# A change to a kernel

A Trainium2 kernel in Tile for eight cores. Each change is traced through the code before it is run; then its result is given, and at the end why.

## The inputs

From the reference program:

~~~python
D_MODEL = 2048
BATCH = 1
SEQ = 512
DEPTH = 1
PLE_DIM = 256
HEAD_DIM = 128
ATTN_HEADS = 8
RET_HEADS = 8
ATTN_WIDTH = ATTN_HEADS * HEAD_DIM
RET_WIDTH = RET_HEADS * HEAD_DIM
MIX_WIDTH = ATTN_WIDTH + RET_WIDTH
IN_COLS = 3 * ATTN_WIDTH + 4 * RET_WIDTH
D_FF = -(-(8 * D_MODEL) // (3 * 256)) * 256
MOBA_BLOCK = 256
MOBA_TOPK = 3
MOBA_Q_CHUNK = 32
RET_CHUNK = 128
ROPE_THETA = 10000.0
RMS_EPS = 1e-6
NEG_INF = -1e30
kernel_name = "hymba_moba_retnet_hybrid_layer"
_drawn_inputs = setup_float32
def setup_float32(seed: int = 0) -> dict:
    key = jax.random.key(0)
    ks = jax.random.split(key, 20)
    f32 = jnp.float32
    nrm = lambda k, shape, fan: jax.random.normal(k, shape, f32) * (fan ** -0.5)
    gain = lambda k, shape: 1.0 + 0.05 * jax.random.normal(k, shape, f32)
    return {
        "x": jax.random.normal(ks[0], (BATCH, SEQ, D_MODEL), f32),
        "p": jax.random.normal(ks[1], (DEPTH, BATCH, SEQ, PLE_DIM), f32),
        "g_mix": gain(ks[2], (DEPTH, D_MODEL)),
        "w_in": nrm(ks[3], (DEPTH, D_MODEL, IN_COLS), D_MODEL),
        "q_norm": gain(ks[4], (DEPTH, HEAD_DIM)),
        "k_norm": gain(ks[5], (DEPTH, HEAD_DIM)),
        "g_ret": gain(ks[6], (DEPTH, RET_WIDTH)),
        "w_o": nrm(ks[7], (DEPTH, MIX_WIDTH, D_MODEL), MIX_WIDTH),
        "g_ffn": gain(ks[8], (DEPTH, D_MODEL)),
        "w_gate": nrm(ks[9], (DEPTH, D_MODEL, D_FF), D_MODEL),
        "w_up": nrm(ks[10], (DEPTH, D_MODEL, D_FF), D_MODEL),
        "w_down": nrm(ks[11], (DEPTH, D_FF, D_MODEL), D_FF),
        "g_ple": gain(ks[12], (DEPTH, D_MODEL)),
        "w_ple_gate": nrm(ks[13], (DEPTH, D_MODEL, D_MODEL), D_MODEL),
        "b_ple_gate": 0.01 * jax.random.normal(ks[14], (DEPTH, D_MODEL), f32),
        "w_ple_proj": nrm(ks[15], (DEPTH, PLE_DIM, D_MODEL), PLE_DIM),
    }
def setup_float32(seed=0):
    import zlib
    import numpy as np
    out = dict(_drawn_inputs(seed))
    spreads = {}
    factors = {'q_norm': 8.0, 'k_norm': 8.0, 'g_ret': 2.746, 'g_ple': 23.881, 'b_ple_gate': 200.0}
    for name, (base, spread) in spreads.items():
        noise = np.random.default_rng([zlib.crc32(name.encode()), seed]).standard_normal(out[name].shape)
        drawn = base * np.exp(spread * noise) if base else spread * noise
        out[name] = __import__('jax').numpy.asarray(drawn.astype(out[name].dtype))
    for name, factor in factors.items():
        out[name] = (out[name] * factor).astype(out[name].dtype)
    return out
def setup_inputs():
    return {k: jnp.asarray(v).astype(jnp.bfloat16) for k, v in setup_float32(0).items()}
~~~

## The kernel

This version passes the check below.

~~~python
import numpy as np
from concourse import bass, mybir
GROUPS = [list(range(8))]
ALL = ("core_a", "core_b", "hbm")
BF = mybir.dt.bfloat16
F32 = mybir.dt.float32
ACT = mybir.ActivationFunctionType
ALU = mybir.AluOpType
AXX = mybir.AxisListType.X
P = 128
NT = 4
EPS = 1e-6
NEG = -1e30
def input_shard_spec():
    return {
        "x": (None, None, ALL),
        "w_in": (None, None, ALL),
        "g_mix": (None, ALL),
        "w_o": (None, None, ALL),
        "w_gate": (None, None, ALL),
        "w_up": (None, None, ALL),
        "w_down": (None, ALL, None),
        "w_ple_gate": (None, None, ALL),
        "w_ple_proj": (None, None, ALL),
        "g_ffn": (None, ALL),
        "g_ple": (None, ALL),
        "b_ple_gate": (None, ALL),
        "g_ret": (None, ALL),
    }
def _rope_tables():
    pos = np.arange(512, dtype=np.float32)
    fa = np.power(np.float32(10000.0), -np.arange(0, 128, 2, dtype=np.float32) / np.float32(128))
    fr = np.power(np.float32(10000.0), -np.linspace(0.0, 1.0, 64, dtype=np.float32))
    out = []
    for f in (fa, fr):
        ang = (pos[:, None] * f[None, :].astype(np.float32)).astype(np.float32)
        out += [np.cos(ang), np.sin(ang)]
    tab = np.stack(out, axis=1).astype(np.float32)
    return np.ascontiguousarray(tab.reshape(NT, P, 4 * 64).transpose(1, 0, 2).reshape(P, -1))
def _consts():
    q = np.arange(P)
    mask = np.where(q[None, :] > q[:, None], np.float32(NEG), np.float32(0.0))
    h = np.arange(8, dtype=np.float32)
    lg = np.log(1.0 - np.power(2.0, -5.0 - h)).astype(np.float32)
    lg = np.broadcast_to(lg, (P, 8)).copy().view(np.uint16).view(mybir.dt.np(BF))
    return np.concatenate([np.concatenate([np.eye(P, dtype=np.float32), mask], axis=1).astype(mybir.dt.np(BF)), lg], axis=1)
def kernel(tc, ins, outs):
    nc = tc.nc
    v, s, pe, sp = nc.vector, nc.scalar, nc.tensor, nc.sync
    out = outs[0][0]
    x = ins["x"][0]
    rope_d = nc.inline_tensor(_rope_tables(), name="rope_tab")
    const_d = nc.inline_tensor(_consts(), name="const_tab")
    from contextlib import ExitStack
    with ExitStack() as es:
        wp = es.enter_context(tc.sbuf_pool(name="weights", bufs=1))
        wsh = es.enter_context(tc.sbuf_pool(name="wshared", bufs=16))
        cp = es.enter_context(tc.sbuf_pool(name="consts", bufs=1))
        w1 = es.enter_context(tc.sbuf_pool(name="work1", bufs=1))
        wk = es.enter_context(tc.sbuf_pool(name="work", bufs=2))
        bg = es.enter_context(tc.sbuf_pool(name="big", bufs=10))
        ps = es.enter_context(tc.psum_pool(name="psum", bufs=8))
        def big(shape, dt=BF):
            return bg.tile(shape, dt, name="big", tag="big")
        def bank(dt=F32):
            return ps.tile([P, 512 if dt == F32 else 1024], dt, name="bank", tag="bank")
        order = [[("x", 0), ("x", 1), ("z", 0), ("z", 1), ("x", 2), ("mix", 0)], [("z", 2), ("x1", 0), ("mix", 1)], [("x1", 1), ("z", 3), ("mix", 2)],
                 [("rs", 0)], [("x1", 2), ("x2", 0), ("mix", 3)], [("rs", 1)], [("x1", 3), ("o", 0), ("x2", 1)], [("rs", 2)],
                 [("o", 1), ("x2", 2)], [("aa", 0), ("aa", 1), ("xh", 0), ("xh", 1), ("o", 2), ("o", 3)]]
        opened = {}
        def open_next():
            if not order or order[0][0][0] == "rs":
                return
            dsts = [[big([P, 8, {"o": 256, "mix": 256, "aa": 128, "z": 128, "xh": 128 + 2 * t}.get(kind, 258)], F32 if kind == "z" else BF)
                     for _ in range(2 if (kind, t) == ("x", 2) else 1)] for kind, t in order[0]]
            cm = tc.collective(replica_groups=GROUPS, shared_outs=[d_[:] for dst in dsts for d_ in dst], sems=len(dsts))
            cc = cm.__enter__()
            for key, dst, sem in zip(order[0], dsts, cc.sems):
                opened[key] = [cm, cc, dst, sem, 0]
        def send(kind, t, *srcs):
            e = opened[kind, t]
            how = {"rearrange": "R p S f -> S p R f"} if kind in ("aa", "z") else {"repeat": "R p f -> S p R f"}
            e[4] = sum(e[1].remote_dma_broadcast_einops(d_[:], src, remote_sem=e[3], **how) for d_, src in zip(e[2], srcs))
        def recv(kind, t):
            cm, cc, dst, sem, inc = opened.pop((kind, t))
            cc.wait_inc(sem, inc, acquire=[d_[:] for d_ in dst])
            if not opened:
                cm.__exit__(None, None, None)
                order.pop(0)
                open_next()
            return dst if len(dst) > 1 else dst[0]
        def gather(kind, t, src):
            send(kind, t, src)
            return recv(kind, t)
        def reduce_scatter(t, dst, src):
            assert order.pop(0) == [("rs", t)]
            with tc.collective(replica_groups=GROUPS, shared_outs=[dst], shared_ins=[src], sems=1) as cc:
                (recv,) = cc.sems
                inc = cc.remote_dma_broadcast_einops(dst, src, remote_sem=recv, reduce="R p S n -> S p n", op=ALU.add)
                cc.wait_inc(recv, inc, acquire=[dst], acquire_for_writing=[src])
            open_next()
        xown = cp.tile([P, NT, 256], BF, name="xown")
        sp.dma_start(out=xown[:], in_=x.rearrange("(t p) c -> p t c", p=P))
        cst = cp.tile([P, 272], BF, name="cst")
        s.dma_start(out=cst[:], in_=const_d[:, :])
        gv = cp.tile([8, P], BF, name="gv")
        gvm = cp.tile([2, P], BF, name="gvm")
        sp.dma_start(out=gvm[:], in_=ins["g_mix"][0].rearrange("(k p) -> k p", p=P))
        warm_in = cp.tile([P, 1], F32, name="warm_in")
        v.memset(warm_in[:], 0.0)
        s.activation(warm_in[:], warm_in[:], ACT.Square)
        qkg = cp.tile([P, 2, P], BF, name="qkg")
        bple = cp.tile([P, 256], BF, name="bple")
        win = [wsh.tile([P, 7, P], BF, name="wsh", tag="wsh") for k in range(16)]
        wv = ins["w_in"][0].rearrange("(k p) (s c) -> k p s c", p=P, s=7)
        paced, win_dma = [], []
        SYNC = mybir.DependencyInfo(mybir.DependencyClass.Sync, mybir.DependencyReason.DATA)
        def load(dst, src, depth=5):
            i = sp.dma_start(out=dst, in_=src)
            i = getattr(i, "ins", i)
            if len(paced) >= depth:
                tc.add_manual_dep(i, paced[-depth].name, SYNC, reason="pace the bulk loads")
            paced.append(i)
            return i
        for k in range(16):
            win_dma.append(load(win[k][:], wv[k], 3 if k < 6 else 4))
            if k == 10:
                for r, n in enumerate(("g_ffn", "g_ple")):
                    sp.dma_start(out=gv[2 * r : 2 * r + 2, :], in_=ins[n][0].rearrange("(k p) -> k p", p=P))
                sp.dma_start(out=gv[4:5, :], in_=ins["g_ret"][:, :])
        rope = cp.tile([P, NT, 2, 2, 64], F32, name="rope")
        rope2 = rope[:].rearrange("p t a b f -> p (t a b f)")
        apid, vpid = s.partition_id(), v.partition_id()
        asend = {j: ((apid * 7 + j) & 7) * P for j in range(7)}
        vsend = {j: ((vpid * 7 + j) & 7) * P for j in (3, 4, 5, 6, 7)}
        arecv = {i: ((((apid + (i + 1)) >> 3) + i) & 7) * P for i in range(7)}
        vrecv = {i: ((((vpid + (i + 1)) >> 3) + i) & 7) * P for i in range(2)}
        wo = [wp.tile([P, 4, 256], BF, name=f"wo{i}") for i in range(4)]
        wgu = [wp.tile([P, 2, 704], BF, name=f"wgu{k}") for k in range(16)]
        decay = cp.tile([P, NT, P], F32, name="decay")
        def load_mid():
            i = load(rope2[:, 0:256], rope_d[:, 0:256], 4)
            tc.add_manual_dep(i, last_copy[0].name, SYNC, reason="these loads behind the first exchange of heads")
            sp.dma_start(out=qkg[:, 0, :], in_=ins["q_norm"][0].partition_broadcast(P))
            sp.dma_start(out=qkg[:, 1, :], in_=ins["k_norm"][0].partition_broadcast(P))
            wov = ins["w_o"][0].rearrange("(k p) c -> p k c", p=P)
            for i in range(4):
                load(wo[i][:], wov[:, 4 * i : 4 * i + 4, :], 4)
                if i == 1:
                    load(rope2[:, 256:512], rope_d[:, 256:512], 4)
            for a, n in enumerate(("w_gate", "w_up")):
                for k in range(16):
                    load(wgu[k][:, a, :], ins[n][0][k * P : (k + 1) * P, :], 4 + a)
            load(rope2[:, 512:1024], rope_d[:, 512:1024])
        wtl = [wp.tile([P, P], BF, name=f"wtl{k}") for k in range(16)]
        def build_tail(a):
            for k in range(16):
                nc.gpsimd.tensor_copy(wtl[k][:, 64 * a : 64 * a + 64], wgu[k][:, a, 640:704])
        rel = decay
        def build_rel():
            nc.gpsimd.iota(rel[:], [[-P, NT], [1, P]], base=P * (NT - 1), channel_multiplier=-1, allow_small_or_imprecise_dtypes=True)
            nc.gpsimd.affine_select(rel[:, NT - 1, :], rel[:, NT - 1, :], [[1, P]], ALU.is_ge, 1e6, base=0, channel_multiplier=-1)
        def build_decay():
            lg = cp.tile([P, 2], F32, name="lg")
            v.memset(lg[:, 1:2], -0.5 * float(np.log(128.0)))
            s.copy(lg[:, 0:1], cst[:, 256:272].bitcast(F32)[:, bass.ds(apid, 1)])
            s.activation(decay[:].rearrange("p a c -> p (a c)"), rel[:].rearrange("p a c -> p (a c)"), ACT.Exp, bias=lg[:, 1:2], scale=lg[:, 0:1])
        wd = {}
        wd5 = [wp.tile([P, 1024], BF, name=f"wd5_{g}") for g in range(2)]
        for g in range(2):
            nc.gpsimd.memset(wd5[g][64:128, :], 0.0)
        def load_late():
            for g in range(2):
                for k in range(6):
                    n = P if k < 5 else 64
                    w = wd5[g] if k == 5 else wsh.tile([P, 1024], BF, name="wsh", tag="wsh")
                    wd[k, g] = w
                    load(w[0:n, :], ins["w_down"][0][k * P : k * P + n, g * 1024 : (g + 1) * 1024])
            for i in range(4):
                w = wsh.tile([P, 4, 256], BF, name="wsh", tag="wsh")
                wpg.append(w)
                load(w[:], wpv[:, 4 * i : 4 * i + 4, :])
            load(bple[:], ins["b_ple_gate"][0].partition_broadcast(P))
            load(pin[:], ins["p"][0, 0].rearrange("(t p) c -> p t c", p=P))
            load(wpj[:], ins["w_ple_proj"][0].rearrange("(k p) c -> p k c", p=P))
        pin = cp.tile([P, NT, 256], BF, name="pin")
        wpj = wp.tile([P, 2, 256], BF, name="wpj")
        wpg = []
        wpv = ins["w_ple_gate"][0].rearrange("(k p) c -> p k c", p=P)
        idb = cst[:, 0:P]
        msk = cst[:, P : 2 * P]
        mcol = cp.tile([P, 1], BF, name="mcol")
        v.memset(mcol[:], 1.0 / 2048.0)
        onb = cp.tile([P, P], BF, name="onb")
        v.memset(onb[:], 1.0)
        gT = cp.tile([P, 7], F32, name="gT")
        gmix, gffn, gple, gret = gT[:, 0:2], gT[:, 2:4], gT[:, 4:6], gT[:, 6:7]
        def gains(lo, n, src):
            gp = bank(BF)
            pe.transpose(gp[:, 0:n], src[0:n, :], idb[0:n, 0:n])
            v.tensor_copy(gT[:, lo : lo + n], gp[:, 0:n])
        idf = cp.tile([P, P], F32, name="idf")
        ms = cp.tile([P, NT], F32, name="ms")
        rxs = cp.tile([P, NT], F32, name="rxs")
        rx = [rxs[:, i : i + 1] for i in range(NT)]
        hT = {}
        I32 = mybir.dt.int32
        def rsqrt(o, i, between=()):
            other = list(between)
            def gap():
                if other:
                    other.pop(0)()
            n = i.shape[1]
            h = wk.tile([P, 4], F32, name="nwh")
            y = wk.tile([P, 4], F32, name="nwy")
            y2 = wk.tile([P, 4], F32, name="nwz")
            hh, yy, zz = h[:, 0:n], y[:, 0:n], y2[:, 0:n]
            v.tensor_scalar(hh, i, EPS, -0.5, ALU.add, ALU.mult)
            gap()
            v.tensor_scalar(yy.bitcast(I32), hh.bitcast(I32), 1, -1, ALU.logical_shift_right, ALU.bitwise_xor)
            gap()
            v.tensor_scalar(yy.bitcast(I32), yy.bitcast(I32), float(0x9EF759E0), None, ALU.add)
            gap()
            for it in range(2):
                for c in range(n):
                    cc = slice(c, c + 1)
                    v.scalar_tensor_tensor(y2[:, cc], y[:, cc], h[:, cc], y[:, cc], ALU.mult, ALU.mult)
                gap()
                v.scalar_tensor_tensor(o if it == 1 else yy, zz, 1.5, yy, ALU.add, ALU.mult)
                if it == 0:
                    gap()
            while other:
                gap()
        def stage_x(t, after=None):
            pay = w1.tile([P, 258], BF, name=f"pay0_{t}")
            jk = wk.tile([P, 256], BF, name="jk0")
            tp = bank(BF)
            for b in range(2):
                pe.transpose(tp[:, b * P : (b + 1) * P], xown[:, t, b * P : (b + 1) * P], idb)
            if t == 0:
                gains(0, 2, gvm)
            s.activation(jk[:], xown[:, t, :], ACT.Square, scale=2048.0**-0.5, accum_out=ms[:, t : t + 1])
            for b in range(2):
                v.tensor_scalar(pay[:, b * P : (b + 1) * P], tp[:, b * P : (b + 1) * P], gmix[:, b : b + 1], None, ALU.mult)
            e = nc.gpsimd if after is not None else v
            i = e.tensor_copy(pay[:, 256:257], ms[:, t : t + 1])
            if after is not None:
                tc.add_manual_dep(getattr(i, "ins", i), after.name, SYNC, reason="this exchange behind the loads that come first")
            e.tensor_tensor(pay[:, 257:258], ms[:, t : t + 1], pay[:, 256:257], ALU.subtract)
            return pay
        def stat_x(m, t):
            for i in range(2):
                v.tensor_reduce(m[:, i : i + 1], hT[t + i][:, :, 256:258], mybir.AxisListType.XY, ALU.add)
        zall, zpay, last_copy = {}, {}, {}
        def own_slot(pf, start, j):
            at = pf[:, bass.ds(start, P)]
            return bass.AP(tensor=at.tensor, offset=at.offset, ap=[list(d) for d in at.ap], runtime_checks=at.runtime_checks,
                           dep_tracking_offset=pf[:, j * P : (j + 1) * P].offset)
        def stage_a(t):
            za, zb = bank(), bank()
            pay = big([P, 8, P], F32)
            zpay[t] = pay
            pf = pay[:].rearrange("p a b -> p (a b)")
            v.memset(own_slot(pf, vsend[7], 7), 0.0)
            for k in range(16):
                st, sp_ = k == 0, k == 15
                hk = hT[t][:, k // 2, (k % 2) * P : (k % 2 + 1) * P]
                pe.matmul(za[:, 0:512], hk, win[k][:, 0:4, :], start=st, stop=sp_)
                pe.matmul(zb[:, 0:384], hk, win[k][:, 4:7, :], start=st, stop=sp_)
                yield
            for j in (4, 0, 5, 1, 6, 2, 3):
                src = za[:, j * P : (j + 1) * P] if j < 4 else zb[:, (j - 4) * P : (j - 3) * P]
                if t == 0 and j > 2:
                    i = v.tensor_scalar(own_slot(pf, vsend[j], j), src, rx[t], None, ALU.mult)
                    last_copy[0] = getattr(i, "ins", i)
                else:
                    s.activation(own_slot(pf, asend[j], j), src, ACT.Copy, scale=rx[t])
            yield
            if t:
                send("z", t, pay[:])
            zall[t] = recv("z", t)
        qkT = [cp.tile([P, 4, P], BF, name=f"qkT{t}") for t in range(NT)]
        vv = [cp.tile([P, 2, P], BF, name=f"vv{t}") for t in range(NT)]
        mixall = {}
        def stage_b(t):
            z = zall[t][:].rearrange("p a b -> p (a b)")
            n = t + 1
            def sec(i, where=arecv):
                return z[:, bass.ds(where[i], P)]
            m2 = wk.tile([P, 2], F32, name="m2")
            jk = wk.tile([P, 2, P], BF, name="jk")
            za_s = w1.tile([P, 2, P], F32, name="za_s")
            za_r = w1.tile([P, 2, P], F32, name="za_r")
            ma_, mr_ = [w1.tile([P, 2, 2, 64], F32, name=f"mb{kind}") for kind in range(2)]
            zr_s = w1.tile([P, 2, P], F32, name="zr_s")
            for h in range(2):
                s.activation(jk[:, h, :], sec(h), ACT.Square, scale=128.0**-0.5, accum_out=m2[:, h : h + 1])
            s.copy(zr_s[:, 0, :], sec(3))
            s.copy(zr_s[:, 1, :], sec(4))
            s.copy(vv[t][:, 1, :], sec(5))
            s.copy(vv[t][:, 0, :], sec(2))
            zg = wk.tile([P, P], F32, name="zg")
            s.activation(zg[:], sec(6), ACT.Copy, scale=0.5)
            sl = wk.tile([P, P], F32, name="sl")
            s.activation(sl[:], zg[:], ACT.Tanh)
            qk = wk.tile([P, 4, P], BF, name="qk")
            def rope_steps(kind, z_, m_, dst, e):
                z4 = z_[:].rearrange("p h (a f) -> p (h a) f", a=2)
                m4 = m_[:].rearrange("p h a f -> p (h a) f")
                zz = z_[:].rearrange("p h (a f) -> p h a f", a=2)
                dd = dst.rearrange("p h (a f) -> p h a f", a=2)
                cos, sin = [rope[:, t, kind, i, :].unsqueeze(1).to_broadcast([P, 4, 64]) for i in range(2)]
                return [lambda: e.tensor_tensor(m4, z4, sin, ALU.mult), lambda: e.tensor_tensor(z4, z4, cos, ALU.mult),
                        lambda: e.tensor_tensor(dd[:, :, 0, :], zz[:, :, 0, :], m_[:, :, 1, :], ALU.subtract),
                        lambda: e.tensor_tensor(dd[:, :, 1, :], zz[:, :, 1, :], m_[:, :, 0, :], ALU.add)]
            steps = rope_steps(1, zr_s, mr_, qk[:, 2:4, :], nc.gpsimd)
            for step in steps[:3]:
                step()
            yield
            sqk = wk.tile([P, 2], F32, name="sqk")
            for h in range(2):
                v.tensor_tensor(za_s[:, h, :], sec(h, vrecv), qkg[:, h, :], ALU.mult)
            rsqrt(sqk[:], m2[:], rope_steps(0, za_s, ma_, za_r[:], v))
            for h in range(2):
                v.tensor_scalar(qk[:, h, :], za_r[:, h, :], sqk[:, h : h + 1], None, ALU.mult)
            rope_steps(1, zr_s, mr_, qk[:, 2:4, :], v)[3]()
            yield
            tp = bank(BF)
            for h in range(4):
                pe.transpose(tp[:, h * P : (h + 1) * P], qk[:, h, :], idb)
            v.tensor_copy(qkT[t][:].rearrange("p a b -> p (a b)"), tp[:, 0:512])
            yield
            R = bank()
            for j in range(n):
                pe.matmul(R[:, j * P : (j + 1) * P], qkT[j][:, 3, :], qkT[t][:, 2, :], start=True, stop=True)
            S = bank()
            for j in range(n):
                pe.matmul(S[:, j * P : (j + 1) * P], qkT[t][:, 0, :], qkT[j][:, 1, :], start=True, stop=j < t)
            pe.matmul(S[:, t * P : n * P], idb, msk, start=False, stop=True)
            nm = wk.tile([P, 2], F32, name="nm")
            v.tensor_reduce(nm[:, 0:1], S[:, 0 : n * P], AXX, ALU.max, negate=True)
            v.tensor_scalar(nm[:, 1:2], nm[:, 0:1], 128.0**-0.5, None, ALU.mult)
            pf = w1.tile([P, 512], F32, name="pf")
            l = wk.tile([P, 2], F32, name="l")
            s.activation(pf[:, 0 : n * P], S[:, 0 : n * P], ACT.Exp, bias=nm[:, 1:2],
                         scale=128.0**-0.5, accum_out=l[:, 0:1])
            pr = wk.tile([P, 512], BF, name="pr")
            v.tensor_tensor(pr[:, 0 : n * P], R[:, 0 : n * P],
                            decay[:, NT - n :, :].rearrange("p a b -> p (a b)"), ALU.mult)
            yield
            rr = bank()
            for j in range(n):
                pe.matmul(rr[:, 0:P], pr[:, j * P : (j + 1) * P], vv[j][:, 1, :], start=j == 0, stop=j == t)
            mr = wk.tile([P, 4], F32, name="mr")
            s.activation(jk[:, 0, :], rr[:, 0:P], ACT.Square, scale=128.0**-0.5, accum_out=mr[:, 0:1])
            v.reciprocal(l[:, 1:2], l[:, 0:1])
            pb = wk.tile([P, 512], BF, name="pb")
            v.tensor_scalar(pb[:, 0 : n * P], pf[:, 0 : n * P], l[:, 1:2], None, ALU.mult)
            yield
            pt = bank(BF)
            for j in range(n):
                pe.transpose(pt[:, j * P : (j + 1) * P], pb[:, j * P : (j + 1) * P], idb)
            pts = wk.tile([P, 512], BF, name="pts")
            s.copy(pts[:, 0 : n * P], pt[:, 0 : n * P])
            v.scalar_tensor_tensor(sl[:], sl[:], 1.0, zg[:], ALU.add, ALU.mult)
            rm = mr[:, 3:4]
            rsqrt(rm, mr[:, 0:1])
            ro = wk.tile([P, P], BF, name="ro")
            v.scalar_tensor_tensor(ro[:], rr[:, 0:P], rm, sl[:], ALU.mult, ALU.mult)
            yield
            aT = bank()
            for j in range(n):
                pe.matmul(aT[:, 0:P], vv[j][:, 0, :], pts[:, j * P : (j + 1) * P], start=j == 0, stop=j == t)
            rT = bank(BF)
            pe.transpose(rT[:, 0:P], ro[:], idb)
            mix = wk.tile([P, 2, P], BF, name="mix")
            v.tensor_copy(mix[:, 0, :], aT[:, 0:P])
            v.tensor_scalar(mix[:, 1, :], rT[:, 0:P], gret, None, ALU.mult)
            send("mix", t, mix[:].rearrange("p a b -> p (a b)"))
            yield
            mixall[t] = recv("mix", t)
        def stat_rows(t, sq, pay):
            st = bank()
            for b in range(2):
                pe.matmul(st[:, 0:1], sq[:, b, :], mcol[:], start=b == 0, stop=b == 1)
            v.tensor_copy(pay[:, 256:257], st[:, 0:1])
            v.tensor_tensor(pay[:, 257:258], st[:, 0:1], pay[:, 256:257], ALU.subtract)
        def token_scale(recv, name):
            m = wk.tile([P, 2], F32, name=name + "m")
            mh = wk.tile([P, 1], F32, name=name + "h")
            ml = wk.tile([P, 1], F32, name=name + "l")
            mb16 = wk.tile([P, 1], BF, name=name + "b")
            v.tensor_reduce(m[:, 0:1], recv[:, :, 256:258], mybir.AxisListType.XY, ALU.add)
            rsqrt(m[:, 1:2], m[:, 0:1])
            v.tensor_copy(mb16[:], m[:, 1:2])
            v.tensor_copy(mh[:], mb16[:])
            v.tensor_tensor(ml[:], m[:, 1:2], mh[:], ALU.subtract)
            dg = wk.tile([P, 2, P], BF, name=name + "g")
            v.tensor_scalar(dg[:, 0, :], idb, mh[:], None, ALU.mult)
            v.tensor_scalar(dg[:, 1, :], idb, ml[:], None, ALU.mult)
            def spread():
                rb = bank()
                for i in range(2):
                    pe.matmul(rb[:, 0:P], onb[:], dg[:, i, :], start=i == 0, stop=i == 1)
                o = wk.tile([P, P], F32, name=name + "d")
                v.tensor_copy(o[:], rb[:, 0:P])
                return o
            return spread
        x1o, x1all, rb2s, x2o, x2all = {}, {}, {}, {}, {}
        def stage_c(t):
            pay = wk.tile([P, 258], BF, name="pay2")
            sq = wk.tile([P, 2, P], BF, name="sq")
            xo = cp.tile([P, 256], F32, name=f"x1o{t}")
            x1o[t] = xo
            xcs = []
            for b in range(2):
                xc = bank()
                xcs.append(xc)
                cs = slice(b * P, (b + 1) * P)
                pe.matmul(xc[:, 0:P], xown[:, t, cs], idb, start=True, stop=False)
                for h in range(2):
                    for R in range(8):
                        k = h * 8 + R
                        pe.matmul(xc[:, 0:P], wo[k // 4][:, k % 4, cs], mixall[t][:, R, h * P : (h + 1) * P],
                                  start=False, stop=k == 15)
                s.activation(sq[:, b, :], xc[:, 0:P], ACT.Square)
                v.tensor_scalar(pay[:, cs], xc[:, 0:P], gffn[:, b : b + 1], None, ALU.mult)
                yield
            for b in range(2):
                s.copy(xo[:, b * P : (b + 1) * P], xcs[b][:, 0:P])
            yield
            stat_rows(t, sq, pay)
            x1all[t] = gather("x1", t, pay[:])
        hTs = [cp.tile([P, 6, P], BF, name=f"ffh{i}") for i in range(2)]
        for i in range(2):
            nc.gpsimd.memset(hTs[i][64:128, 5, :], 0.0)
        def stage_f(t):
            xa = x1all[t]
            G, Z = bank(), bank()
            def blocks(dst, j, w):
                for k in range(16):
                    pe.matmul(dst[:, j * P : (j + 1) * P], w(k),
                              xa[:, k // 2, (k % 2) * P : (k % 2 + 1) * P], start=k == 0, stop=k == 15)
            for j in range(4):
                blocks(G, j, lambda k: wgu[k][:, 0, j * P : (j + 1) * P])
                if j == 1:
                    spread = token_scale(xa, "rs1")
                if j == 3:
                    rs = spread()
                yield
            blocks(Z, 0, lambda k: wgu[k][:, 0, 512:640])
            rb2 = wk.tile([P, P], F32, name="rb2")
            v.scalar_tensor_tensor(rb2[:], rs[:], 0.5, rs[:], ALU.mult, ALU.mult)
            rb2s[t] = rb2
            h = hTs[t % 2]
            gs = w1.tile([P, 6, P], F32, name="gs")
            gf = gs[:].rearrange("p a b -> p (a b)")
            v.tensor_tensor(gs[:, 0:4, :], G[:].rearrange("p (a b) -> p a b", a=4), rs[:].unsqueeze(1).to_broadcast([P, 4, P]), ALU.mult)
            s.activation(gf[:, 0:512], gf[:, 0:512], ACT.Tanh, scale=0.5)
            yield
            blocks(Z, 1, lambda k: wgu[k][:, 1, 512:640])
            v.scalar_tensor_tensor(gf[:, 0:512], gf[:, 0:512], 1.0, G[:], ALU.add, ALU.mult)
            if t == NT - 1:
                v.tensor_tensor(gs[:, 0:4, :], gs[:, 0:4, :], rb2[:].unsqueeze(1).to_broadcast([P, 4, P]), ALU.mult)
            v.tensor_tensor(gs[:, 4, :], Z[:, 0:P], rs[:], ALU.mult)
            s.activation(gf[:, 512:640], gf[:, 512:640], ACT.Tanh, scale=0.5)
            yield
            for j in range(4):
                U = bank()
                blocks(U, 0, lambda k: wgu[k][:, 1, j * P : (j + 1) * P])
                if j == 0:
                    v.scalar_tensor_tensor(gf[:, 512:640], gf[:, 512:640], 1.0, Z[:, 0:P], ALU.add, ALU.mult)
                    if t == NT - 1:
                        v.tensor_tensor(gs[:, 4, :], gs[:, 4, :], rb2[:], ALU.mult)
                    v.tensor_tensor(h[:, 4, :], gf[:, 512:640], Z[:, P : 2 * P], ALU.mult)
                v.tensor_tensor(h[:, j, :], gf[:, j * P : (j + 1) * P], U[:, 0:P], ALU.mult)
                if j == 2:
                    v.scalar_tensor_tensor(gf[0:64, 640:768], gf[0:64, 640:768], 1.0, Z2[0:64, 0:P], ALU.add, ALU.mult)
                    if t == NT - 1:
                        v.tensor_tensor(gs[0:64, 5, :], gs[0:64, 5, :], rb2[0:64, :], ALU.mult)
                    v.tensor_tensor(h[0:64, 5, :], gf[0:64, 640:768], Z2[64:128, 0:P], ALU.mult)
                yield
                if j == 1:
                    Z2 = bank()
                    blocks(Z2, 0, lambda k: wtl[k][:])
                    v.tensor_tensor(gs[0:64, 5, :], Z2[0:64, 0:P], rs[0:64, :], ALU.mult)
                    s.activation(gf[0:64, 640:768], gf[0:64, 640:768], ACT.Tanh, scale=0.5)
                    yield
            last = t == NT - 1
            pay = [big([P, 8, P]) for g in range(2)] if last else big([P, 2048])
            for g in range(4):
                dn = bank()
                for j in range(4):
                    c = 8 * (g % 2) + 2 * j + g // 2 if last else g * 4 + j
                    for i, k in enumerate((4, 0, 1, 5, 2, 3)):
                        pe.matmul(dn[:, j * P : (j + 1) * P], wd[k, c // 8][:, (c % 8) * P : (c % 8 + 1) * P], h[:, k, :],
                                  start=i == 0, stop=i == 5)
                if last:
                    dst = pay[g // 2][:, 4 * (g % 2) : 4 * (g % 2) + 4, :].rearrange("p a b -> p (a b)")
                    v.tensor_copy(dst[:, 0:256], dn[:, 0:256])
                    s.copy(dst[:, 256:512], dn[:, 256:512])
                    if g % 2:
                        rsd[t, g // 2] = gather("aa", g // 2, pay[g // 2][:])
                else:
                    if g % 2:
                        v.tensor_copy(pay[:, g * 512 : (g + 1) * 512], dn[:])
                    else:
                        s.copy(pay[:, g * 512 : (g + 1) * 512], dn[:])
                    if g == 3:
                        r = wk.tile([P, 256], BF, name="rsd")
                        reduce_scatter(t, r[:], pay[:].rearrange("p (s n) -> p s n", s=8))
                        rsd[t] = r
                yield
        rsd = {}
        def stage_d(t):
            x2 = x1o[t]
            tm = wk.tile([P, 256], F32, name="tm")
            v.tensor_tensor(tm[:].rearrange("p (a b) -> p a b", a=2), rsd[t][:].rearrange("p (a b) -> p a b", a=2),
                            rb2s[t][:].unsqueeze(1).to_broadcast([P, 2, P]), ALU.mult)
            v.tensor_tensor(x2[:], x2[:], tm[:], ALU.add)
            x2o[t] = x2
            pay = wk.tile([P, 258], BF, name="pay4")
            sq = wk.tile([P, 2, P], BF, name="sq4")
            s.activation(sq[:].rearrange("p a b -> p (a b)"), x2[:], ACT.Square)
            v.tensor_tensor(pay[:, 0:256].rearrange("p (a b) -> p a b", a=2), x2[:].rearrange("p (a b) -> p a b", a=2),
                            gple.unsqueeze(2).to_broadcast([P, 2, P]), ALU.mult)
            yield
            stat_rows(t, sq, pay)
            x2all[t] = gather("x2", t, pay[:])
        def stage_d_last():
            t = NT - 1
            x2 = x1o[t]
            x2o[t] = x2
            sq = wk.tile([P, 2, P], BF, name="sq4")
            x2all[t] = []
            for b in range(2):
                pay = w1.tile([P, 128 + 2 * b], BF, name=f"pay5_{b}")
                cs = slice(b * P, (b + 1) * P)
                acc = bank()
                for R in range(8):
                    pe.matmul(acc[:, 0:P], idb, rsd[t, b][:, R, :], start=R == 0, stop=R == 7)
                v.tensor_tensor(x2[:, cs], x2[:, cs], acc[:, 0:P], ALU.add)
                s.activation(sq[:, b, :], x2[:, cs], ACT.Square)
                v.tensor_scalar(pay[:, 0:P], x2[:, cs], gple[:, b : b + 1], None, ALU.mult)
                if b == 1:
                    st = bank()
                    for i in range(2):
                        pe.matmul(st[:, 0:1], sq[:, i, :], mcol[:], start=i == 0, stop=i == 1)
                    v.tensor_copy(pay[:, 128:129], st[:, 0:1])
                    v.tensor_tensor(pay[:, 129:130], st[:, 0:1], pay[:, 128:129], ALU.subtract)
                yield
                x2all[t].append(gather("xh", b, pay[:]))
                yield
        def warm(n, src):
            w = bank()
            for _ in range(n):
                pe.matmul(w[:], idb, src, start=True, stop=True)
        proj = cp.tile([P, NT, 256], F32, name="proj")
        def stage_p(t):
            tp = bank(BF)
            for b in range(2):
                pe.transpose(tp[:, b * P : (b + 1) * P], pin[:, t, b * P : (b + 1) * P], idb)
            pT = wk.tile([P, 2, P], BF, name="pT")
            v.tensor_copy(pT[:].rearrange("p a b -> p (a b)"), tp[:, 0:256])
            yield
            pj = bank()
            for k in range(2):
                pe.matmul(pj[:, 0:256], pT[:, k, :], wpj[:, k, :], start=k == 0, stop=k == 1)
            v.tensor_scalar(proj[:, t, :], pj[:, 0:256], 0.5, None, ALU.mult)
        def stage_e(t):
            xa = x2all[t]
            m = wk.tile([P, 2], F32, name="me")
            v.tensor_reduce(m[:, 0:1], xa[:, :, 256:258], mybir.AxisListType.XY, ALU.add)
            rsqrt(m[:, 1:2], m[:, 0:1])
            yield
            xt = bank()
            for b in range(2):
                pe.transpose(xt[:, b * P : (b + 1) * P], x2o[t][:, b * P : (b + 1) * P], idf[:])
            pg = bank()
            for k in range(16):
                pe.matmul(pg[:, 0:256], xa[:, k // 2, (k % 2) * P : (k % 2 + 1) * P], wpg[k // 4][:, k % 4, :],
                          start=k == 0, stop=k == 15)
            yield
            pre = wk.tile([P, 256], F32, name="pre")
            v.scalar_tensor_tensor(pre[:], pg[:, 0:256], m[:, 1:2], bple[:], ALU.mult, ALU.add)
            s.activation(pre[:], pre[:], ACT.Tanh, scale=0.5)
            v.scalar_tensor_tensor(pre[:], pre[:], 1.0, proj[:, t, :], ALU.add, ALU.mult)
            po = wk.tile([P, 256], BF, name="po")
            v.tensor_tensor(po[:], pre[:], xt[:, 0:256], ALU.add)
            oa = gather("o", t, po[:])
            if t < 2:
                store(t, oa)
            else:
                late[t] = oa
        late = {}
        def store(t, oa):
            return sp.dma_start(out=out[t * P : (t + 1) * P, :], in_=oa[:].rearrange("p r f -> p (r f)"))
        def stage_e_last():
            t = NT - 1
            xt = bank()
            for b in range(2):
                pe.transpose(xt[:, b * P : (b + 1) * P], x2o[t][:, b * P : (b + 1) * P], idf[:])
            xs = wk.tile([P, 256], F32, name="xs")
            s.copy(xs[:], xt[:, 0:256])
            pg = [bank(), bank()]
            pre = wk.tile([P, 256], F32, name="pre")
            po = wk.tile([P, 256], BF, name="po")
            m = wk.tile([P, 2], F32, name="me")
            yield
            def gate(b, c):
                for R in range(8):
                    k = 2 * R + b
                    pe.matmul(pg[c][:, 0:P], x2all[t][b][:, R, 0:P], wpg[k // 4][:, k % 4, c * P : (c + 1) * P],
                              start=b == 0 and R == 0, stop=b == 1 and R == 7)
            gate(0, 0)
            gate(0, 1)
            yield
            v.tensor_reduce(m[:, 0:1], x2all[t][1][:, :, 128:130], mybir.AxisListType.XY, ALU.add)
            rsqrt(m[:, 1:2], m[:, 0:1])
            gate(1, 0)
            gate(1, 1)
            for c in range(2):
                cs = slice(c * P, (c + 1) * P)
                v.scalar_tensor_tensor(pre[:, cs], pg[c][:, 0:P], m[:, 1:2], bple[:, cs], ALU.mult, ALU.add)
                s.activation(pre[:, cs], pre[:, cs], ACT.Tanh, scale=0.5)
            for c in range(2):
                cs = slice(c * P, (c + 1) * P)
                v.scalar_tensor_tensor(pre[:, cs], pre[:, cs], 1.0, proj[:, t, cs], ALU.add, ALU.mult)
            for c in range(2):
                cs = slice(c * P, (c + 1) * P)
                i = v.tensor_tensor(po[:, cs], pre[:, cs], xs[:, cs], ALU.add)
            oa = gather("o", t, po[:])
            j = store(2, late[2])
            tc.add_manual_dep(getattr(j, "ins", j), getattr(i, "ins", i).name, SYNC, reason="this store behind the last exchange")
            store(t, oa)
        def run(g, n=1):
            for _ in range(n):
                next(g, None)
        with tc.manual_schedule(engines={mybir.EngineType.PE, mybir.EngineType.DVE, mybir.EngineType.Activation, mybir.EngineType.Pool, mybir.EngineType.SP}):
            c = [stage_c(t) for t in range(NT)]
            d = [stage_d(t) for t in range(NT)]
            e = [stage_e(t) for t in range(NT)]
            f = [stage_f(t) for t in range(NT)]
            open_next()
            b = [stage_b(t) for t in range(NT)]
            d[NT - 1] = stage_d_last()
            pays = {0: stage_x(0)}
            send("x", 0, pays[0][:])
            pays[1] = stage_x(1)
            send("x", 1, pays[1][:])
            hT[0], hT[1] = recv("x", 0), recv("x", 1)
            pays[2], pays[3] = stage_x(2, win_dma[11]), stage_x(3, win_dma[11])
            send("x", 2, pays[2][:], pays[3][:])
            warm(6, xown[:, 0:2, :])
            build_rel()
            v.tensor_copy(idf[:], idb)
            mx = wk.tile([P, 2], F32, name="mx")
            stat_x(mx, 0)
            rsqrt(rxs[:, 0:2], mx[:])
            build_decay()
            a = [stage_a(t) for t in range(NT)]
            run(a[0], 4)
            for n in (2, 2, 2, 3, 3):
                run(a[0], n)
                run(a[1])
            run(a[0])
            load_mid()
            send("z", 0, zpay[0][:])
            hT[2], hT[3] = recv("x", 2)
            mx2 = wk.tile([P, 2], F32, name="mx")
            stat_x(mx2, 2)
            rsqrt(rxs[:, 2:4], mx2[:])
            run(a[0])
            run(a[1], 3)
            gains(2, 5, gv)
            run(a[1], 8)
            run(b[0], 2)
            run(a[1])
            run(a[2], 4)
            run(b[0])
            run(a[1])
            run(a[2], 1)
            run(b[0])
            run(a[2], 2)
            run(b[0])
            run(a[2], 2)
            run(b[0])
            run(a[2], 3)
            run(b[0])
            run(b[1], 2)
            run(a[2], 4)
            run(b[0])
            run(a[2])
            run(a[3], 3)
            run(c[0], 3)
            run(a[3])
            run(c[0])
            run(b[1])
            run(a[2])
            run(a[3], 2)
            run(b[1])
            run(a[3], 3)
            run(b[1])
            run(a[3], 1)
            run(b[1])
            run(a[3], 1)
            load_late()
            p_ = [stage_p(t) for t in range(NT)]
            def weave(g, plan):
                for i in range(15):
                    run(g)
                    for x_ in plan.get(i, ()):
                        x_() if callable(x_) else run(x_)
            B1, B2, B3 = b[1], b[2], b[3]
            C1, C2, C3 = c[1], c[2], c[3]
            D0, D1, D2, D3 = d
            E0, E1, E2, E3 = e
            A3 = a[3]
            weave(f[0], {0: [B1, A3, A3, A3], 1: [A3, A3, A3, B1], 2: [lambda: build_tail(0), C1, C1, C1], 3: [C1], 4: [A3, lambda: build_tail(1)],
                         5: [B2, B2], 8: [B2], 9: [B2], 10: [B2], 11: [B2], 12: [B2], 13: [B2]})
            weave(f[1], {0: [B3], 1: [B3], 3: [C2, C2, C2], 4: [C2, B3], 5: [B3], 6: [B3, D0], 8: [B3], 9: [D0], 10: [B3], 12: [B3]})
            weave(f[2], {1: [p_[0]], 3: [C3, C3, C3], 4: [C3, p_[0]], 5: [E0], 6: [E0, D1], 7: [E0], 9: [D1, p_[1]],
                         11: [p_[1], p_[2]], 12: [p_[2], p_[3]], 13: [E1, p_[3]]})
            weave(f[3], {0: [E1], 1: [E1], 6: [D2], 9: [D2], 12: [E2]})
            E3 = stage_e_last()
            run(D3)
            run(E2)
            run(D3)
            run(D3)
            run(D3, 2)
            run(E3)
            run(E2)
            run(E3)
            warm(4, wo[0][:, 0:2, :])
            run(E3)
~~~

## The check

Each version is built for the chip and then run in the instruction-level simulator with its race detector on. The run must end, and the outputs must be finite and agree with the reference within bounds. A version can fail by a data race, a semaphore race, a deadlock, NaN or inf, wrong values, a read of memory that it has not written, or a refusal by the build. The simulator fills memory that was never written with NaN and refuses most reads of bytes that still belong to an earlier tile. Tile gives a tile its slot at its first write; tiles of one tag take their slots in the order in which the code first writes them, while other ready work may be reordered; a deadlock over slots is found when the kernel is built.

## Change 1, to the kernel above

~~~diff
--- before.py
+++ after.py
@@ -66,12 +66,12 @@
             return ps.tile([P, 512 if dt == F32 else 1024], dt, name="bank", tag="bank")
         order = [[("x", 0), ("x", 1), ("z", 0), ("z", 1), ("x", 2), ("mix", 0)], [("z", 2), ("x1", 0), ("mix", 1)], [("x1", 1), ("z", 3), ("mix", 2)],
                  [("rs", 0)], [("x1", 2), ("x2", 0), ("mix", 3)], [("rs", 1)], [("x1", 3), ("o", 0), ("x2", 1)], [("rs", 2)],
-                 [("o", 1), ("x2", 2)], [("aa", 0), ("aa", 1), ("xh", 0), ("xh", 1), ("o", 2), ("o", 3)]]
+                 [("o", 1), ("x2", 2)], [("aa", 0), ("aa", 1), ("xh", 0), ("xh", 1), ("st", 3), ("o", 2), ("o", 3)]]
         opened = {}
         def open_next():
             if not order or order[0][0][0] == "rs":
                 return
-            dsts = [[big([P, 8, {"o": 256, "mix": 256, "aa": 128, "z": 128, "xh": 128 + 2 * t}.get(kind, 258)], F32 if kind == "z" else BF)
+            dsts = [[big([P, 8, {"o": 256, "mix": 256, "aa": 128, "z": 128, "xh": 128, "st": 1}.get(kind, 258)], F32 if kind in ("z", "st") else BF)
                      for _ in range(2 if (kind, t) == ("x", 2) else 1)] for kind, t in order[0]]
             cm = tc.collective(replica_groups=GROUPS, shared_outs=[d_[:] for dst in dsts for d_ in dst], sems=len(dsts))
             cc = cm.__enter__()
@@ -489,16 +489,17 @@
             last = t == NT - 1
             pay = [big([P, 8, P]) for g in range(2)] if last else big([P, 2048])
             for g in range(4):
-                dn = bank()
+                dns = [bank(), bank()] if last else [bank()] * 2
                 for j in range(4):
+                    dn = dns[j // 2]
                     c = 8 * (g % 2) + 2 * j + g // 2 if last else g * 4 + j
                     for i, k in enumerate((4, 0, 1, 5, 2, 3)):
                         pe.matmul(dn[:, j * P : (j + 1) * P], wd[k, c // 8][:, (c % 8) * P : (c % 8 + 1) * P], h[:, k, :],
                                   start=i == 0, stop=i == 5)
                 if last:
                     dst = pay[g // 2][:, 4 * (g % 2) : 4 * (g % 2) + 4, :].rearrange("p a b -> p (a b)")
-                    v.tensor_copy(dst[:, 0:256], dn[:, 0:256])
-                    s.copy(dst[:, 256:512], dn[:, 256:512])
+                    v.tensor_copy(dst[:, 0:256], dns[0][:, 0:256])
+                    s.copy(dst[:, 256:512], dns[1][:, 256:512])
                     if g % 2:
                         rsd[t, g // 2] = gather("aa", g // 2, pay[g // 2][:])
                 else:
@@ -534,7 +535,7 @@
             sq = wk.tile([P, 2, P], BF, name="sq4")
             x2all[t] = []
             for b in range(2):
-                pay = w1.tile([P, 128 + 2 * b], BF, name=f"pay5_{b}")
+                pay = w1.tile([P, 128], BF, name=f"pay5_{b}")
                 cs = slice(b * P, (b + 1) * P)
                 acc = bank()
                 for R in range(8):
@@ -542,14 +543,16 @@
                 v.tensor_tensor(x2[:, cs], x2[:, cs], acc[:, 0:P], ALU.add)
                 s.activation(sq[:, b, :], x2[:, cs], ACT.Square)
                 v.tensor_scalar(pay[:, 0:P], x2[:, cs], gple[:, b : b + 1], None, ALU.mult)
+                send("xh", b, pay[:])
+                yield
                 if b == 1:
                     st = bank()
                     for i in range(2):
                         pe.matmul(st[:, 0:1], sq[:, i, :], mcol[:], start=i == 0, stop=i == 1)
-                    v.tensor_copy(pay[:, 128:129], st[:, 0:1])
-                    v.tensor_tensor(pay[:, 129:130], st[:, 0:1], pay[:, 128:129], ALU.subtract)
-                yield
-                x2all[t].append(gather("xh", b, pay[:]))
+                    ms3 = w1.tile([P, 1], F32, name="ms3")
+                    v.tensor_copy(ms3[:], st[:, 0:1])
+                    send("st", t, ms3[:])
+                x2all[t].append(recv("xh", b))
                 yield
         def warm(n, src):
             w = bank()
@@ -580,6 +583,8 @@
             for k in range(16):
                 pe.matmul(pg[:, 0:256], xa[:, k // 2, (k % 2) * P : (k % 2 + 1) * P], wpg[k // 4][:, k % 4, :],
                           start=k == 0, stop=k == 15)
+                if t == 2 and k == 9:
+                    yield
             yield
             pre = wk.tile([P, 256], F32, name="pre")
             v.scalar_tensor_tensor(pre[:], pg[:, 0:256], m[:, 1:2], bple[:], ALU.mult, ALU.add)
@@ -588,11 +593,7 @@
             po = wk.tile([P, 256], BF, name="po")
             v.tensor_tensor(po[:], pre[:], xt[:, 0:256], ALU.add)
             oa = gather("o", t, po[:])
-            if t < 2:
-                store(t, oa)
-            else:
-                late[t] = oa
-        late = {}
+            store(t, oa)
         def store(t, oa):
             return sp.dma_start(out=out[t * P : (t + 1) * P, :], in_=oa[:].rearrange("p r f -> p (r f)"))
         def stage_e_last():
@@ -615,10 +616,10 @@
             gate(0, 0)
             gate(0, 1)
             yield
-            v.tensor_reduce(m[:, 0:1], x2all[t][1][:, :, 128:130], mybir.AxisListType.XY, ALU.add)
-            rsqrt(m[:, 1:2], m[:, 0:1])
             gate(1, 0)
             gate(1, 1)
+            v.tensor_reduce(m[:, 0:1], recv("st", t)[:], mybir.AxisListType.XY, ALU.add)
+            rsqrt(m[:, 1:2], m[:, 0:1])
             for c in range(2):
                 cs = slice(c * P, (c + 1) * P)
                 v.scalar_tensor_tensor(pre[:, cs], pg[c][:, 0:P], m[:, 1:2], bple[:, cs], ALU.mult, ALU.add)
@@ -628,10 +629,8 @@
                 v.scalar_tensor_tensor(pre[:, cs], pre[:, cs], 1.0, proj[:, t, cs], ALU.add, ALU.mult)
             for c in range(2):
                 cs = slice(c * P, (c + 1) * P)
-                i = v.tensor_tensor(po[:, cs], pre[:, cs], xs[:, cs], ALU.add)
+                v.tensor_tensor(po[:, cs], pre[:, cs], xs[:, cs], ALU.add)
             oa = gather("o", t, po[:])
-            j = store(2, late[2])
-            tc.add_manual_dep(getattr(j, "ins", j), getattr(i, "ins", i).name, SYNC, reason="this store behind the last exchange")
             store(t, oa)
         def run(g, n=1):
             for _ in range(n):
@@ -716,20 +715,21 @@
             D0, D1, D2, D3 = d
             E0, E1, E2, E3 = e
             A3 = a[3]
-            weave(f[0], {0: [B1, A3, A3, A3], 1: [A3, A3, A3, B1], 2: [lambda: build_tail(0), C1, C1, C1], 3: [C1], 4: [A3, lambda: build_tail(1)],
-                         5: [B2, B2], 8: [B2], 9: [B2], 10: [B2], 11: [B2], 12: [B2], 13: [B2]})
-            weave(f[1], {0: [B3], 1: [B3], 3: [C2, C2, C2], 4: [C2, B3], 5: [B3], 6: [B3, D0], 8: [B3], 9: [D0], 10: [B3], 12: [B3]})
-            weave(f[2], {1: [p_[0]], 3: [C3, C3, C3], 4: [C3, p_[0]], 5: [E0], 6: [E0, D1], 7: [E0], 9: [D1, p_[1]],
-                         11: [p_[1], p_[2]], 12: [p_[2], p_[3]], 13: [E1, p_[3]]})
-            weave(f[3], {0: [E1], 1: [E1], 6: [D2], 9: [D2], 12: [E2]})
+            weave(f[0], {0: [B1, A3, A3, A3], 1: [A3, A3, A3, B1], 2: [lambda: build_tail(0), C1, C1, C1], 3: [C1], 4: [A3, lambda: build_tail(1), B2, B2],
+                         8: [B2], 9: [B2], 11: [B2], 12: [B2], 13: [B2, B2]})
+            weave(f[1], {0: [B3], 1: [B3], 3: [C2, C2, C2], 4: [C2, B3], 6: [B3], 11: [B3, D0], 12: [B3, D0], 13: [B3, B3]})
+            weave(f[2], {0: [E0], 1: [E0, p_[0]], 2: [E0], 3: [C3, C3, C3], 4: [C3], 6: [p_[0]], 7: [p_[1]], 8: [p_[1]],
+                         11: [D1, p_[2]], 12: [D1, p_[2]], 13: [p_[3]], 14: [p_[3]]})
+            weave(f[3], {0: [E1], 1: [E1], 2: [E1], 4: [D2], 6: [D2], 12: [E2]})
             E3 = stage_e_last()
             run(D3)
             run(E2)
             run(D3)
             run(D3)
-            run(D3, 2)
+            run(E2)
+            run(D3)
+            run(E3)
             run(E3)
             run(E2)
+            run(D3)
             run(E3)
-            warm(4, wo[0][:, 0:2, :])
-            run(E3)
~~~

### Trace

1. The diff, in order.
 - `order`'s last group gains `("st", 3)`. `open_next` shapes "xh" as 128 columns of BF and "st" as `[P, 8, 1]` in F32 (tag "big").
 - `stage_f`, last tile: `dns` holds two PSUM banks per `g` instead of one.
 - `stage_d_last`: `pay5_b` is 128 wide. "xh" is sent before a yield. The statistic goes out as F32 `ms3` through "st".
 - `stage_e`: an extra yield at `k == 9` for `t == 2`. `late` is gone, so every tile stores at once.
 - `stage_e_last`: `recv("st", t)` comes after `gate(1, 1)`. The deferred store and its manual dependency are removed.
 - The four `weave` plans and the tail are reordered, and the last `warm` is dropped.

2. Does `send("st", t, ms3[:])` fit its destination? "st" falls to the repeat pattern `R p f -> S p R f`, with f = 1. The source is `[P, 1]` F32 and the destination `[P, 8, 1]` F32. The reader reduces over "XY" on `[:, :, :]`, giving the sum of eight core values, which matches the former hi plus lo sum. `ms3` is written by `v.tensor_copy(ms3[:], st[:, 0:1])` before the send. Closed.

3. Do `dns` columns line up? For j = 0, 1 the bank is `dns[0]`, columns 0 to 255; for j = 2, 3 it is `dns[1]`, columns 256 to 511. The copies read `dns[0][:, 0:256]` and `dns[1][:, 256:512]`, exactly the written columns, now with DVE and ScalarE in different banks. For the other tiles `[bank()] * 2` is one bank under two indices. Closed.

4. Do the "big" slots suffice with seven destinations in the last group? It opens once x2_2 is received, during `f[3]` trip 6. Held then: x1_3, x2_2 and 7 destinations, 9 slots, plus o1 until its store. The first `pay` of the last `stage_f` is written at trip 11, and the last read of x1_3 is the `blocks(U, ...)` of trip 10. So at trip 11 there are x2_2, 7 and 2 pays, which is 10 of 10. Closed.

5. Yield counts for the plans. `stage_f` has 15 trips: trips 0 to 3 for G, 4 and 5 for Z, 6 and 7 for U, 8 for Z2, 9 and 10 for U, 11 to 14 for g. The reduce-scatter runs at trip 14, ahead of that trip's plan entries. `stage_b` takes 8 runs, with the send in the 7th and recv in the 8th. `stage_c` takes 4, `stage_d` takes 2, `stage_e` takes 3 (4 for t = 2), and `stage_p` takes 2.

6. Do the groups close in time? In `f[0]`, A3 reaches its 18th run at trip 4 (11 + 3 + 3 + 1), and B2 runs 2 + 1 + 1 + 1 + 1 + 2 = 8 by trip 13, so mix2 is received before `rs 0` at trip 14. In `f[1]`, B3 runs 1 + 1 + 1 + 1 + 1 + 1 + 2 = 8 by trip 13, C2 gathers x1_2 at trip 4, and D0 gathers x2_0 at trip 12; the group closes before `rs 1`. In `f[2]`, E0 gathers o0 at trip 2, C3 gathers x1_3 at trip 4, and D1 gathers x2_1 at trip 12; then comes `rs 2`. In `f[3]`, E1 gathers o1 at trip 2 and D2 gathers x2_2 at trip 6, so the last group is open before "aa" 0 at trip 12. The assertion on `order.pop(0)` holds each time.

7. The tail. D3 run 1 sends xh 0, run 2 receives it, run 3 sends xh 1, and run 4 sends "st" and receives xh 1. E3 run 2 reads `x2all[t][0]`, already received, and run 3 reads `x2all[t][1]` and receives "st". E2's fourth run, with o2, precedes E3's o3. No name is popped twice. Closed.

8. Who writes what E0 reads, now that E0 moves to the front of `f[2]`? E0's runs are at trips 0, 1 and 2. It needs `x2all[0]`, from D0 at `f[1]` trip 12, and `x2o[0]`, from trip 11. It needs group 6 open for o0; that opened after `rs 1` at `f[1]` trip 14. It also needs `wpg` and `bple`, both issued in `load_late` before the weaves. All of these are in place.

9. E0's third run also executes `v.scalar_tensor_tensor(pre[:], pre[:], 1.0, proj[:, t, :], ALU.add, ALU.mult)` with t = 0. The only writer of `proj[:, 0, :]` is `v.tensor_scalar(proj[:, t, :], pj[:, 0:256], 0.5, ...)`, in the second run of `p_[0]`. Is that second run ahead of trip 2? The plan for `f[2]` has `1: [E0, p_[0]]`, `2: [E0]`, and the second `p_[0]` at `6: [p_[0]]`. At trip 1 `p_[0]` runs only its transposes and the `pT` copy, then yields. At trip 2 E0 reads `proj[:, 0, :]`; the write comes four trips later.

10. Could the conditional yield move that read later? `if t == 2 and k == 9: yield` does not fire for t = 0, so E0 has three runs, and trip 2 is the last one, with the `proj` read and the gather of o0.

11. Could Tile order the write first? Dependencies follow the traced order: a write traced after a read is placed behind it, and both are DVE instructions under `manual_schedule`. `proj` is a "consts" tile (bufs = 1) with no memset and no earlier write anywhere; `p_` is first run in `f[2]`. So at that read no byte of `proj` has been written, and the tile has not even taken a slot.

12. The other tiles: `p_[1]` finishes at `f[2]` trip 8 and E1 reads at `f[3]` trip 2. `p_[2]` finishes at trip 12 and `p_[3]` at trip 14, both ahead of E2 and E3. Only row block 0 is exposed. In the earlier plan `p_[0]` finished at trip 4 and E0's third run was at trip 7.

13. Weighing. The collectives, slots, banks and the new "st" exchange hold up by the lines above. The read of `proj[:, 0, :]` ahead of its only write is fixed by program order, so it occurs on every schedule. It is met as a read of a tile with no writer; if it were let through, NaN would travel into `po` and output rows 0 to 127. The forecast is a failure by a read of memory never written.

Verdict before the run: it reads memory that it has not written, or goes out of bounds (chance of passing: 3 in 100).

### Result

The version read memory that it had not written, or went out of bounds.

~~~text
concourse.bass_interp.WorkerFailure: Worker process crashed during simulation: 1 (exit code 1), 2 (exit code 1), 3 (exit code 1), 4 (exit code 1), 5 (exit code 1), 6 (exit code 1), 7 (exit code 1), 8 (exit code 1)
Worker 1 raised RuntimeError: Attempt to read data for sbuf tensor proj_230 (id: 87) accessed memory that's uninitialized
(The other workers' errors are in this exception's `raised`, and on stderr.)
~~~

## Trying a fix

Step 9 found it: the tensor `proj_230` (id 87) in worker 1's message is `proj`, read as `proj[:, 0, :]` by E0's third run at trip 2 of `weave(f[2], ...)`, while its only writer, the second run of `p_[0]`, waits until trip 6. Step 12 clears the other row blocks.

~~~diff
--- before.py
+++ after.py
@@ -719,5 +719,5 @@
                          8: [B2], 9: [B2], 11: [B2], 12: [B2], 13: [B2, B2]})
             weave(f[1], {0: [B3], 1: [B3], 3: [C2, C2, C2], 4: [C2, B3], 6: [B3], 11: [B3, D0], 12: [B3, D0], 13: [B3, B3]})
-            weave(f[2], {0: [E0], 1: [E0, p_[0]], 2: [E0], 3: [C3, C3, C3], 4: [C3], 6: [p_[0]], 7: [p_[1]], 8: [p_[1]],
+            weave(f[2], {0: [E0], 1: [E0, p_[0]], 2: [p_[0], E0], 3: [C3, C3, C3], 4: [C3], 7: [p_[1]], 8: [p_[1]],
                          11: [D1, p_[2]], 12: [D1, p_[2]], 13: [p_[3]], 14: [p_[3]]})
             weave(f[3], {0: [E1], 1: [E1], 2: [E1], 4: [D2], 6: [D2], 12: [E2]})
~~~

The second run of `p_[0]` now writes `proj[:, 0, :]` just before E0 reads it. Its inputs `pin` and `wpj` are issued in `load_late`. At trip 2 the live banks are `G`, E0's `xt` and `pg`, and `pj`: 4 of 8. No collective, big tile or other trip moves. What remains is a later fault that the crash hid, most likely in the new "st" exchange or the reordered tail, whose run counts and slots come out right. Chance of passing: 87 in 100.

The patched version passed the check.

The run confirms that the write to `proj[:, 0, :]` now precedes E0's read, and that the "st" exchange and the new tail pass too; the patched version was not run on a chip. The patch cures the fault with one line and gives up only the gap between the two runs of `p_[0]` and its old place at trip 6. Holding E0's third run until after trip 6 would be another place to mend.

## Why change 1 failed

The rule: code issued earlier cannot read a buffer that only later code writes; the traced order sets which comes first. Before the change, `p_[0]` ended three trips ahead of E0's third run.

A chip would be exposed too (not run): the gate would multiply whatever bytes an earlier use had left there, so output rows 0 to 127 could not be trusted.

The trace in hindsight. The forecast was right. Step 9 decided it, and steps 10 to 12 confirmed the only writer and limited the exposure to block 0. The trip counts (15 for `stage_f`, 8 for `stage_b`, 18 for A3) recount correctly. Step 4 has one slip: it counts two pays at trip 11, but `pay[1]` is first written at g = 2, which is trip 13, so nine slots are held at trip 11 by its own list and ten only from trip 13; its conclusion that ten slots suffice stands. The patched version keeps the "st" exchange, the split banks, the ten "big" slots and the tail order, and its pass bears out the conclusions of steps 2 to 7 in the simulator. The message names only the read side; the missing write rests on the code.

To carry over. When generator stages are re-interleaved, for each moved stage list every tile it reads and check that the run that writes the tile comes before the run that reads it, also within one trip. Here the pair was `proj`, written by `stage_p` and read by `stage_e`.
